# A change to a kernel

A Trainium2 kernel in raw Bass. Each change is traced through the code before it is run; then its result is given, and at the end why.

## The inputs

From the reference program:

~~~python
D_MODEL = 2048
BATCH = 1
SEQ = 512
DEPTH = 1
D_HEAD = 64
N_ATTN_HEADS = D_MODEL // 256
D_VALUE = 2 * D_HEAD
ATTN_WIDTH = N_ATTN_HEADS * D_VALUE
CONV_WIDTH = D_MODEL // 2
CONV_SIZE = 3
Q_BLOCK = 128
ROPE_THETA = 10000.0
NORM_EPS = 1e-5
DEEPNORM_ALPHA = (2.0 * DEPTH) ** 0.25
DEEPNORM_BETA = (8.0 * DEPTH) ** -0.25
SEG_WIDTHS = (ATTN_WIDTH, ATTN_WIDTH, ATTN_WIDTH, ATTN_WIDTH,
              CONV_WIDTH, CONV_WIDTH, CONV_WIDTH, CONV_WIDTH,
              D_MODEL, D_MODEL)
IN_WIDTH = sum(SEG_WIDTHS)
SEG_SPLITS = tuple(int(v) for v in np.cumsum(SEG_WIDTHS)[:-1])
kernel_name = "hybrid_diffattn_shortconv_gated_deepnorm"
_drawn_inputs = setup_inputs
def setup_inputs(seed: int = 0) -> dict:
    key = jax.random.key(seed)
    ks = jax.random.split(key, 20)
    f32 = jnp.float32
    L, D = DEPTH, D_MODEL
    nrm = lambda k, shape: jax.random.normal(k, shape, f32)
    x = nrm(ks[0], (BATCH, SEQ, D))
    c = nrm(ks[1], (BATCH, D))
    positions = jnp.broadcast_to(jnp.arange(SEQ, dtype=jnp.int32), (BATCH, SEQ))
    w_mod = nrm(ks[2], (L, D, 3 * D)) * (0.2 * D ** -0.5)
    b_mod = nrm(ks[3], (L, 3 * D)) * 0.02
    col_scale = jnp.concatenate([
        jnp.full((w,), DEEPNORM_BETA if i in (2, 6) else 1.0, f32)
        for i, w in enumerate(SEG_WIDTHS)])
    w_in = nrm(ks[4], (L, D, IN_WIDTH)) * (D ** -0.5) * col_scale
    lq1 = nrm(ks[5], (L, D_HEAD)) * 0.1
    lk1 = nrm(ks[6], (L, D_HEAD)) * 0.1
    lq2 = nrm(ks[7], (L, D_HEAD)) * 0.1
    lk2 = nrm(ks[8], (L, D_HEAD)) * 0.1
    subln_gain = 1.0 + 0.02 * nrm(ks[9], (L, D_VALUE))
    conv_w = nrm(ks[10], (L, CONV_SIZE, CONV_WIDTH)) * (CONV_SIZE ** -0.5)
    w_proj_a = nrm(ks[11], (L, ATTN_WIDTH, D)) * (DEEPNORM_BETA * ATTN_WIDTH ** -0.5)
    w_proj_b = nrm(ks[12], (L, CONV_WIDTH, D)) * (DEEPNORM_BETA * CONV_WIDTH ** -0.5)
    w_out = nrm(ks[13], (L, D, D)) * (DEEPNORM_BETA * D ** -0.5)
    ln_gain = 1.0 + 0.02 * nrm(ks[14], (L, D))
    ln_bias = 0.02 * nrm(ks[15], (L, D))
    return {"x": x, "c": c, "positions": positions, "w_mod": w_mod, "b_mod": b_mod,
            "w_in": w_in, "lambda_q1": lq1, "lambda_k1": lk1, "lambda_q2": lq2,
            "lambda_k2": lk2, "subln_gain": subln_gain, "conv_w": conv_w,
            "w_proj_a": w_proj_a, "w_proj_b": w_proj_b, "w_out": w_out,
            "ln_gain": ln_gain, "ln_bias": ln_bias}
def setup_inputs(seed=0):
    import zlib
    import numpy as np
    out = dict(_drawn_inputs(seed))
    spreads = {}
    factors = {'b_mod': 8.0,
     'lambda_q1': 200.0,
     'lambda_k1': 8.0,
     'lambda_q2': 8.0,
     'lambda_k2': 8.0,
     'subln_gain': 111.29,
     'conv_w': 4.026,
     'w_proj_a': 3.367,
     'w_proj_b': 4.109,
     'ln_gain': 21.425,
     'ln_bias': 21.331}
    for name, (base, spread) in spreads.items():
        noise = np.random.default_rng([zlib.crc32(name.encode()), seed]).standard_normal(out[name].shape)
        drawn = base * np.exp(spread * noise) if base else spread * noise
        out[name] = __import__('jax').numpy.asarray(drawn.astype(out[name].dtype))
    for name, factor in factors.items():
        out[name] = (out[name] * factor).astype(out[name].dtype)
    return out
~~~

## The kernel

This version passes the check below. Parts that the changes do not touch are left out, as marked.

~~~python
from contextlib import ExitStack
import itertools
import numpy as np
import concourse.bass as bass
from concourse import mybir
F32 = mybir.dt.float32
F32R = mybir.dt.float32r
I32 = mybir.dt.int32
ALU = mybir.AluOpType
ACT = mybir.ActivationFunctionType
AX = mybir.AxisListType
P = 128
D = 2048
T = 512
KT = D // P
HEADS = 8
DH = 64
SEG = 1024
NT = T // P
COLS = 512
GATE_A, GATE_B = 8 * SEG, 8 * SEG + D
EPS = 1e-5
ALPHA = 2.0 ** 0.25
LAMBDA_INIT = 0.8 - 0.6
BIG = 3.0e38
RAW_START = 4
BASE = 1
GROUPS = 8
G_COLS = 2 * P
MOD_CHUNKS = 4
MOD_STEPS = 4
SCALE_SLOTS = 8
SHIFT_SLOTS = 4
SHIFTS = D // COLS
SCALE_STEPS = GROUPS * MOD_CHUNKS * MOD_STEPS
Y_PARTS = (((0, 1024), (1024, 2048)),) * (NT - 1) + (((0, 1024), (1024, 1664), (1664, 2048)),)
Y_COUNT = tuple(itertools.accumulate(len(parts) for parts in Y_PARTS))
SHARED = 2
LEAD = 3
SLOTS = 4
HC_HALVES, HC_BLOCKS = 16, 2
MERGE_HALVES, MERGE_BLOCKS = 12, 2
OUT_HALVES, OUT_BLOCKS = 8, 1
MERGES = D // COLS
G2 = GROUPS * 2 + 2
Q0 = G2 + 8
HEAD0 = Q0 + 8
FIRST_BLOCKS = 2
G_TILES = 3
SPILLED = 12
ENDS = SPILLED // 4
A0, A_BLOCK0 = HEAD0 + HEADS * HC_HALVES - HC_HALVES // 2, FIRST_BLOCKS + HEADS * HC_BLOCKS
A_END0 = A0 + MERGE_HALVES
A_END_BLOCK = A_BLOCK0 + MERGE_BLOCKS
B0, B_BLOCK0 = A_END0 + 4 * ENDS, A_END_BLOCK + ENDS
BIAS_PIECES = 6
SHIFT_BEFORE = (G2 + 1, G2 + 4, G2 + 7, Q0 + 3)
O0, O_BLOCK0 = B0 + MERGES * MERGE_HALVES, B_BLOCK0 + MERGES * MERGE_BLOCKS
HALVES = O0 + (D // COLS) * OUT_HALVES
PHASE_TILES = ((3, 2), (1, 0))
SCORE_AT = {(0, 3): (0, 0), (0, 2): (1, 0), (1, 3): (2, 0), (1, 2): (3, 0),
            (0, 1): (0, 0), (0, 0): (0, 256), (1, 1): (1, 0), (1, 0): (1, 256)}
TURNED_AT = {3: (0, 0), 2: (1, 0), 0: (1, 384), 1: (2, 0)}
PROB_AT = {3: 0, 2: 512, 0: 896, 1: 1024}
PACKED = 1280
C_IDENT, C_MASK, C_FREQ, C_SIGN, C_WIDTH = 0, 128, 256, 257, 258
def constants():
    c = np.zeros((P, C_WIDTH), np.float32)
    c[:, C_IDENT:C_IDENT + P] = np.eye(P)
    q, k = np.meshgrid(np.arange(P), np.arange(P), indexing="ij")
    c[:, C_MASK:C_MASK + P] = np.where(k <= q, BIG, -BIG)
    freq = (10000.0 ** (-np.arange(0, DH, 2) / DH)).astype(np.float32)
    c[:, C_FREQ] = np.tile(freq, 4)
    c[:, C_SIGN] = np.where((np.arange(P) // 32) % 2 == 0, -1.0, 1.0)
    return c
def decoder_block(nc, x, xT, cT, positions, w_mod, b_mod, b_cols, w_in, lams, gain, conv_w, w_tail,
                  ln_gain, ln_bias, consts, out):
    ctx = ExitStack()
    with ctx:
        def sb(name, shape, dt=F32, scope=None):
            return (scope or ctx).enter_context(nc.sbuf_tensor(name, shape, dt))
        def sem(name):
            return ctx.enter_context(nc.semaphore(name))
        cst = sb("cst", [P, C_WIDTH])
        c_col = sb("c_col", [P, KT])
        b_col = sb("b_col", [P, 2 * KT])
# ... lines 87 to 101 left out
        raw = sb("raw", [P, 2, 4, COLS])
# ... lines 103 to 109 left out
        def stage(name_shapes):
            scope = ExitStack()
            made = [sb(n, s, d, scope) for n, s, d in name_shapes]
            scope.close()
            return made
# ... lines 115 to 145 left out
        acc = ctx.enter_context(nc.psum_tensor("acc", [P, 4, COLS], F32))
        sc = ctx.enter_context(nc.psum_tensor("sc", [P, 3, 512], F32))
        misc = ctx.enter_context(nc.psum_tensor("misc", [P, 512], F32))
        g_raw = nc.dram_tensor("g_raw", (SPILLED * P, T), F32, kind="Internal").ap().rearrange(
            "(n p) t -> p n t", p=P)
        def scale_in(c):
            at = (c % SCALE_SLOTS) * MOD_STEPS * G_COLS
            return w_mod_in[:, at:at + MOD_STEPS * G_COLS].rearrange("p (k c) -> p k c", k=MOD_STEPS)
        def shift_in(d):
            at = (d % SHIFT_SLOTS) * MOD_STEPS * COLS
            return w_mod_in[:, at:at + MOD_STEPS * COLS].rearrange("p (k c) -> p k c", k=MOD_STEPS)
        def scores(m, t, first, last):
            b, c0 = SCORE_AT[m, t]
            return misc[:, c0 + first:c0 + last] if b == 3 else sc[:, b, c0 + first:c0 + last]
        ident = cst[:, C_IDENT:C_IDENT + P]
        mask = cst[:, C_MASK:C_MASK + P]
        b_in = sem("b_in")
        small_in = sem("small_in")
        ones_set = sem("ones_set")
        c_in = sem("c_in")
        first_x = sem("first_x")
        first_raw = sem("first_raw")
        first_hi = sem("first_hi")
        first_lo = sem("first_lo")
        first_sums = sem("first_sums")
        b_ready = sem("b_ready")
        sums_ready = sem("sums_ready")
        x_landed = [sem(f"x_landed{g}") for g in range(GROUPS)]
        bias_in = sem("bias_in")
        sums_clear = sem("sums_clear")
        scale_landed = [sem(f"scale_landed{s}") for s in range(SCALE_SLOTS)]
        shift_landed = [sem(f"shift_landed{s}") for s in range(SHIFT_SLOTS)]
        mod_step = sem("mod_step")
        shift_ready = sem("shift_ready")
        u2_full = sem("u2_full")
        u2_lo_ready = sem("u2_lo_ready")
        sc_drained = sem("sc_drained")
        g_stored = [sem(f"g_stored{n}") for n in range(4)]
# ... lines 184 to 190 left out
        mod_ready = sem("mod_ready")
# ... lines 192 to 196 left out
        raw_landed = [sem("raw_landed0"), sem("raw_landed1")]
        hi_ready = sem("hi_ready")
        lo_ready = sem("lo_ready")
        half_done = sem("half_done")
# ... lines 201 to 228 left out
        step = sem("step")
# ... lines 230 to 233 left out
        SMALL = 5
        block = ctx.enter_context(nc.Block())
        @block.gpsimd
        def _(pool):
            def store(n, first, tiles, source):
                pool.dma_start(g_raw[:, first:first + tiles, :], source).then_inc(g_stored[n], 16)
            for n in range(4):
                pool.wait_ge(bank_drained[n], 1 + BASE)
# ... lines 242 to 249 left out
            def gate_piece(i, m):
                pool.wait_ge(gate_free, i * 4 + (m + 1))
                pool.dma_start(gate_in[:, :],
                               w_mod[bass.ds(i * (2 * P) + (m // 2) * P, P),
                                     2 * D + (m % 2) * (D // 2):2 * D + (m % 2 + 1) * (D // 2)]
                               ).then_inc(gate_landed, 16)
            def bias_piece(i, j):
                pool.wait_ge(bias_free, i * BIAS_PIECES + (j + 3))
                pool.dma_start(bias_w[:, :],
                               w_in[bass.ds(i * (2 * P) + (j // 3) * P, P),
                                    GATE_A + (j % 3) * COLS:GATE_A + (j % 3 + 1) * COLS]
                               ).then_inc(bias_landed, 16)
            pool.wait_ge(u2_lo_ready, KT)
            with pool.Fori(0, HEADS) as i:
                for m in range(4):
# ... lines 265 to 274 left out
        def _(sp):
            def wait_raw(i, per, u):
                sp.wait_ge(lo_ready, i * (2 * per) + (2 * (u - 1) + RAW_START))
            def head_unit(s, col, raw_slot):
                rows = w_in[s * 4 * P:(s + 1) * 4 * P, 0:4 * SEG]
                quarter(rows, col, raw_slot)
            def conv_unit(s, col, raw_slot):
                rows = w_in[s * 4 * P:(s + 1) * 4 * P, 4 * SEG:8 * SEG]
                quarter(rows, col, raw_slot)
            def quarter(rows, col, raw_slot, tiles=4):
                view = rows.rearrange("(k p) (g c) -> p k g c", p=P, g=4)
                for k in range(tiles):
                    sp.dma_start(raw[:, raw_slot, k, :].rearrange("p (g c) -> p g c", g=4),
                                 view[:, k, :, bass.ds(col, P)]).then_inc(raw_landed[raw_slot], 16)
            def first_tile(k):
                sp.dma_start(x_in[:, k, :], xT[k * P:(k + 1) * P, :]).then_inc(x_landed[0] if k else first_x, 16)
                row = w_in[k * P:(k + 1) * P, GATE_A:GATE_A + (4 + G_TILES) * P]
                landed, each = (raw_landed[0], 32) if k else (first_raw, 16)
                sp.dma_start(raw[:, 0, k, :], row[:, 0:COLS]).then_inc(landed, each)
                sp.dma_start(raw[:, 0, 2 + k, 0:G_TILES * P], row[:, COLS:COLS + G_TILES * P]).then_inc(landed, each)
            def scale_chunk(c):
                g, n = divmod(c, MOD_CHUNKS)
                if c >= SCALE_SLOTS:
                    sp.wait_ge(mod_step, MOD_STEPS * (c - SCALE_SLOTS + 1))
                if SCALE_SLOTS <= c < SCALE_SLOTS + MOD_CHUNKS:
                    sp.wait_ge(first_sums, c - SCALE_SLOTS + 1)
                rows = w_mod[n * MOD_STEPS * P:(n + 1) * MOD_STEPS * P, D + g * G_COLS:D + (g + 1) * G_COLS]
                sp.dma_start(scale_in(c), rows.rearrange("(k p) c -> p k c", p=P)
                             ).then_inc(scale_landed[c % SCALE_SLOTS], 16)
            def shift_chunk(d):
                j, n = divmod(d, MOD_CHUNKS)
                if d < SHIFT_SLOTS:
                    sp.wait_ge(mod_step, SCALE_STEPS - MOD_STEPS * (SCALE_SLOTS - 2 * d - 2))
                else:
                    sp.wait_ge(mod_step, SCALE_STEPS + MOD_STEPS * (d - SHIFT_SLOTS + 1))
                rows = w_mod[n * MOD_STEPS * P:(n + 1) * MOD_STEPS * P, j * COLS:(j + 1) * COLS]
                sp.dma_start(shift_in(d), rows.rearrange("(k p) c -> p k c", p=P)
                             ).then_inc(shift_landed[d % SHIFT_SLOTS], 16)
            def plain_unit(w, r, col, i, per, unit):
                wait_raw(i, per, unit)
                sp.dma_start(raw[:, unit % 2], w[r * 4 * P:(r + 1) * 4 * P, bass.ds(col, COLS)].rearrange(
                    "(k p) c -> p k c", p=P)).then_inc(raw_landed[unit % 2], 64)
            def x_pair(g):
                sp.dma_start(x_in[:, 2 * g:2 * g + 2, :],
                             xT[g * 2 * P:(g + 1) * 2 * P, :].rearrange("(k p) t -> p k t", p=P)
                             ).then_inc(x_landed[g], 16)
            def pair_unit(g):
                if g >= 2:
                    wait_raw(0, 0, g)
                rows = w_in[g * 2 * P:(g + 1) * 2 * P, GATE_A:GATE_A + (4 + G_TILES) * P].rearrange(
                    "(k p) c -> p k c", p=P)
                sp.dma_start(raw[:, g % 2, 0:2, :], rows[:, :, 0:COLS]).then_inc(raw_landed[g % 2], 32)
                sp.dma_start(raw[:, g % 2, 2:4, 0:G_TILES * P], rows[:, :, COLS:COLS + G_TILES * P]
                             ).then_inc(raw_landed[g % 2], 32)
            for n in range(MOD_CHUNKS):
                scale_chunk(n)
            first_tile(0)
            first_tile(1)
            for n in range(MOD_CHUNKS):
                scale_chunk(MOD_CHUNKS + n)
            x_pair(1)
            pair_unit(1)
            for g in range(2, GROUPS):
                scale_chunk(g * MOD_CHUNKS)
                scale_chunk(g * MOD_CHUNKS + 1)
                x_pair(g)
                scale_chunk(g * MOD_CHUNKS + 2)
                pair_unit(g)
                scale_chunk(g * MOD_CHUNKS + 3)
            wait_raw(0, 0, GROUPS)
            sp.dma_start(raw[:, 0, :, :].rearrange("p a (b c) -> p (a b) c", c=P),
                         w_in[:, GATE_A + (4 + G_TILES) * P:GATE_A + (5 + G_TILES) * P].rearrange(
                             "(k p) c -> p k c", p=P)).then_inc(raw_landed[0], 64)
            def gate_unit(r):
                plain_unit(w_in, r, GATE_A + 2 * COLS, 0, 0, G2 // 2 + r)
            def first_unit(r):
                wait_raw(0, 0, Q0 // 2 + r)
                head_unit(r, 0, (Q0 // 2 + r) % 2)
# ... lines 353 to 356 left out
            shift_chunk(3)
            sp.dma_start(cst[:, :], consts).then_inc(small_in, 16)
            sp.dma_start(sin[:, :].bitcast(I32), positions.broadcast_to([P, T])).then_inc(small_in, 16)
            sp.dma_start(conv_col[:, :], conv_w).then_inc(small_in, 16)
            sp.dma_start(gain_col[:, :], gain).then_inc(small_in, 16)
            sp.dma_start(lam_in[:, :, :].rearrange("p a d -> p (a d)"),
                         lams.broadcast_to([P, 4 * DH])).then_inc(small_in, 16)
# ... lines 364 to 408 left out
            for t in range(NT):
                for n, (c0, c1) in enumerate(Y_PARTS[t]):
                    sp.wait_ge(y_ready, Y_COUNT[t] - len(Y_PARTS[t]) + n + 1)
                    sp.dma_start(out[t * P:(t + 1) * P, c0:c1], res[:, t, c0:c1]).then_inc(stored, 16)
            sp.wait_ge(stored, 16 * Y_COUNT[-1])
        @block.scalar
        def _(act):
            def copy(dst, src):
                return act.activation(dst, src, ACT.Copy)
            def round_raw(f, i, per):
                unit = f // 2
                act.wait_ge(raw_landed[unit % 2], i * (16 * per) + 64 * (unit // 2 + 1))
                width = G_TILES * P if f < 2 * GROUPS and f % 2 else COLS
                copy(w_hi[:, f % SLOTS, :, 0:width],
                     raw[:, unit % 2, 2 * (f % 2):2 * (f % 2) + 2, 0:width]).then_inc(hi_ready, 1)
            def round_at(first, i, per, s):
                act.wait_ge(half_done, i * per + (first + s - LEAD + BASE))
                round_raw(first + s, i, per)
            def drain_head(i, z_done):
# ... lines 428 to 435 left out
                copy(v_f[:, :], acc[:, 2, :]).then_inc(bank_drained[2], 1)
                act.wait_ge(half_done, z_done)
                copy(z_a[:, :], acc[:, 3, :])
                act.activation(e_a[:, :], acc[:, 3, :], ACT.Exp, scale=-1.0
                               ).then_inc(bank_drained[3], 1)
                for n, (plain, turned) in enumerate(((q_raw, q_rot), (k_raw, k_rot))):
# ... lines 442 to 445 left out
                    ins.then_inc(qk_swapped, 1)
            act.dma_start(c_col[:, :], cT).then_inc(c_in, 16)
            act.dma_start(b_col[:, :], b_cols).then_inc(b_in, 16)
            act.sem_inc(rms_ready, BASE)
            act.wait_ge(ones_set, 1)
            act.wait_ge(b_in, 16)
            act.activation(b_col[:, KT:2 * KT], b_col[:, KT:2 * KT], ACT.Identity, bias=one_col[:, 0:1]
                           ).then_inc(b_ready, 1)
            def scaled_hi(k):
                act.activation(act_hi[:, k, :], x_in[:, k, :], ACT.Identity,
                               scale=mod[:, KT + k:KT + k + 1]).then_inc(u_ready, 1)
            for k in range(2):
                act.wait_ge(mod_ready, k + 1)
                act.wait_ge(x_landed[0] if k else first_x, 16)
                scaled_hi(k)
                for f in range(2):
                    width = G_TILES * P if f else COLS
                    if k:
                        act.wait_ge(raw_landed[0], 64)
                    else:
                        act.wait_ge(first_raw, 32)
                    copy(w_hi[:, f, k, 0:width], raw[:, 0, 2 * f + k, 0:width]).then_inc(hi_ready if k else first_hi, 1)
            round_raw(2, 0, 0)
            round_raw(3, 0, 0)
            for g in range(1, GROUPS):
                act.wait_ge(mod_ready, g + 2)
                act.wait_ge(x_landed[g], 16)
                for k in (2 * g, 2 * g + 1):
                    scaled_hi(k)
                for f in (2 * g + 2, 2 * g + 3):
                    round_at(f, 0, 0, 0)
            def drain_gates(block, last):
                dst = gate[:, :].rearrange("p (n t) -> p n t", n=4) if block == 0 else g_out
                if block:
                    act.wait_ge(g_stored[1], 16)
                    act.wait_ge(g_stored[2], 16)
                for n in range(4):
                    if n < 3:
                        act.wait_ge(bank_full[n], block + 1)
                    else:
                        act.wait_ge(half_done, last + 1 + BASE)
                    copy(dst[:, n, :], acc[:, n, :]).then_inc(bank_drained[n], 1)
            def add_shift(p):
                act.wait_ge(shift_ready, p // 2 + 1)
                act.wait_ge(half_done, G2 + p + 1 + BASE)
                for k in (2 * p, 2 * p + 1):
                    for dst in (act_hi, x_in):
                        ins = act.activation(dst[:, k, :], x_in[:, k, :], ACT.Identity,
                                             scale=mod[:, KT + k:KT + k + 1], bias=mod[:, k:k + 1])
                    ins.then_inc(u2_full, 1)
            round_at(G2, 0, 0, 0)
            drain_gates(0, 2 * GROUPS - 2)
            round_at(G2, 0, 0, 1)
            act.wait_ge(half_done, 2 * GROUPS + BASE)
            for n in range(G_TILES):
                ins = copy(g_out[:, n, :], sc[:, n, :])
            ins.then_inc(sc_drained, 1)
            round_at(G2, 0, 0, 2)
            round_at(G2, 0, 0, 3)
            act.wait_ge(half_done, G2 + BASE)
            copy(g_out[:, G_TILES, :], misc[:, :]).then_inc(o_drained, 1)
            round_at(G2, 0, 0, 4)
            add_shift(0)
# ... lines 509 to 589 left out
            for s in range(MERGE_HALVES):
                round_at(A0, 0, 0, s + LEAD)
                if s == 7:
                    for n in range(4):
                        if n < 3:
                            act.wait_ge(bank_full[n], A_BLOCK0 + 1)
                        else:
                            act.wait_ge(half_done, A0 + 8 + BASE)
                        act.wait_ge(y_split, HEADS)
                        act.activation(h[:, SPILLED + n, :], acc[:, n, :], ACT.Sigmoid
# ... lines 600 to 609 left out
            def merge_b(i, last=False):
                for s in range(MERGE_HALVES):
                    round_at(B0, i, MERGE_HALVES, s + LEAD)
                    if s == 7:
                        act.wait_ge(y_split, 2 * HEADS)
                        for n in range(4):
# ... lines 616 to 618 left out
                            else:
                                act.wait_ge(half_done, i * MERGE_HALVES + (B0 + 8 + BASE))
                            act.activation(sig_b[:, n, :], acc[:, n, :], ACT.Sigmoid
                                           ).then_inc(bank_drained[n], 1)
                    if last and s > 7:
                        act.wait_ge(half_done, O0 - 4 + BASE)
                        for k in range(3 * (s - 8), 3 * (s - 8) + 3):
                            copy(act_hi[:, k, :], h[:, k, :]).then_inc(h_hi_ready, 1)
# ... lines 627 to 629 left out
            for k in range(KT - 4, KT):
                act.wait_ge(h_ready, k + 1 + BASE)
                copy(act_hi[:, k, :], h[:, k, :]).then_inc(h_hi_ready, 1)
            act.wait_ge(half_done, O0 + BASE)
            act.wait_ge(h_split, KT)
            act.dma_start(res[:, :, :], x.rearrange("(t p) d -> p t d", p=P)).then_inc(late_in, 16)
            act.dma_start(ln_g[:, :], ln_gain.broadcast_to([P, D])).then_inc(late_in, 16)
# ... lines 637 to 643 left out
            for n in range(2):
                f = O0 + last * OUT_HALVES + SHARED + SLOTS + n
                act.wait_ge(raw_landed[(f // 2) % 2], 64 * (f // 4 + 1))
                copy(w_end_hi[:, n], raw[:, (f // 2) % 2, 2 * n:2 * n + 2, :]).then_inc(hi_ready, 1)
            for t in range(NT):
                act.wait_ge(var_ready, t + 1)
# ... lines 650 to 652 left out
        def _(dve):
            count = [0, 0]
            def own(ins):
                ins.then_inc(step, 1)
                count[1] += 1
            def settle(i=0, per=0):
                dve.wait_ge(step, i * per + (count[0] + count[1]))
            def close(per, times=1):
                assert per == count[1], (per, count)
                count[0] += per * times
                count[1] = 0
            def lo_half(first, i, per, s):
                dve.wait_ge(hi_ready, i * per + (first + s + 1))
                f = first + s
                width = G_TILES * P if f < 2 * GROUPS and f % 2 else COLS
                ins = dve.tensor_tensor(w_lo[:, f % SLOTS, :, 0:width],
                                        raw[:, (f // 2) % 2, 2 * (f % 2):2 * (f % 2) + 2, 0:width],
                                        w_hi[:, f % SLOTS, :, 0:width].bitcast(F32), ALU.subtract)
                ins.then_inc(lo_ready, 1)
            for events in (qk_ready, ya_done, yb_done, p_ready, h_ready, *bank_drained):
                dve.sem_inc(events, BASE)
            dve.sem_inc(lo_ready, RAW_START)
            dve.sem_inc(gate_free, 1)
            dve.sem_inc(bias_free, 3)
            own(dve.memset(eps_col[:, :], EPS))
            dve.memset(one_col[:, :], 1.0).then_inc(ones_set, 1)
            dve.wait_ge(c_in, 16)
            def sum_chunk(q, n, rows, width, sums):
                for a in range(MOD_STEPS):
                    e = MOD_STEPS * (MOD_CHUNKS * q + n) + a
                    dst = mod_sum[:, q % 2, a % sums, 0:width]
                    scale = c_col[:, MOD_STEPS * n + a:MOD_STEPS * n + a + 1]
                    if n == 0 and a < sums:
                        if q >= 2:
                            dve.wait_ge(mod_reduced, q - 1)
                        dve.tensor_scalar(dst, rows[:, a, :], scale, None, ALU.mult).then_inc(mod_step, 1)
                    else:
                        dve.wait_ge(mod_step, e + 1 - sums)
                        dve.scalar_tensor_tensor(dst, rows[:, a, :], scale, dst, ALU.mult, ALU.add
                                                 ).then_inc(mod_step, 1)
            def first_sums_of_tile_1(n):
                dve.wait_ge(scale_landed[n], 16)
                sum_chunk(0, n, scale_in(n)[:, :, P:2 * P], P, 2)
            def scale_sums(g, n):
                c = MOD_CHUNKS * g + n
                dve.wait_ge(scale_landed[c % SCALE_SLOTS], 16 * (c // SCALE_SLOTS + 1))
                sum_chunk(g, n, scale_in(c), G_COLS, 2)
                if n == MOD_CHUNKS - 1:
                    dve.wait_ge(mod_step, MOD_STEPS * MOD_CHUNKS * (g + 1))
                    both = mod_sum[:, g % 2, 0, 0:G_COLS], mod_sum[:, g % 2, 1, 0:G_COLS]
                    dve.tensor_tensor(both[0], both[0], both[1], ALU.add).then_inc(sums_ready, 1)
            def shift_sums(d):
                j, n = divmod(d, MOD_CHUNKS)
                dve.wait_ge(shift_landed[d % SHIFT_SLOTS], 16 * (d // SHIFT_SLOTS + 1))
                sum_chunk(GROUPS + j, n, shift_in(d), COLS, 1)
                if n == MOD_CHUNKS - 1:
                    dve.wait_ge(mod_step, MOD_STEPS * MOD_CHUNKS * (GROUPS + j + 1))
                    dve.sem_inc(sums_ready, 1)
            def scale_columns(cols, sums):
                dve.wait_ge(b_ready, 1)
                dve.tensor_tensor(mod[:, KT + cols.start:KT + cols.stop], sums,
                                  b_col[:, KT + cols.start:KT + cols.stop], ALU.add).then_inc(mod_ready, 1)
            def pair_columns(g):
                dve.wait_ge(mod_reduced, g + 1)
                scale_columns(slice(2 * g, 2 * g + 2), misc[:, 2 * g:2 * g + 2])
            def shift_columns(j):
                dve.wait_ge(b_in, 16)
                dve.wait_ge(mod_reduced, GROUPS + j + 1)
                four = slice(4 * j, 4 * j + 4)
                ins = dve.tensor_tensor(mod[:, four], sc[:, 0, four], b_col[:, four], ALU.add)
                ins.then_inc(shift_ready, 1)
            def tile_lo(k):
                dve.wait_ge(u_ready, k + 1)
                dve.scalar_tensor_tensor(act_lo[:, k, :], x_in[:, k, :], mod[:, KT + k:KT + k + 1],
                                         act_hi[:, k, :].bitcast(F32), ALU.mult, ALU.subtract
                                         ).then_inc(u_lo_ready, 1)
            def scaled_lo(g):
                dve.wait_ge(x_landed[g], 16)
                dve.wait_ge(mod_ready, g + 2)
                for k in (2 * g, 2 * g + 1):
                    tile_lo(k)
            def first_tile(k):
                dve.wait_ge(x_landed[0] if k else first_x, 16)
                dve.wait_ge(mod_ready, k + 1)
                tile_lo(k)
                for f in range(2):
                    width = G_TILES * P if f else COLS
                    dve.wait_ge(hi_ready if k else first_hi, f + 1)
                    dve.tensor_tensor(w_lo[:, f, k, 0:width], raw[:, 0, 2 * f + k, 0:width],
                                      w_hi[:, f, k, 0:width].bitcast(F32), ALU.subtract
                                      ).then_inc(lo_ready if k else first_lo, 1)
            def shifted_lo(p):
                for k in (2 * p, 2 * p + 1):
                    dve.wait_ge(u2_full, k + 1)
                    dve.tensor_tensor(act_lo[:, k, :], x_in[:, k, :], act_hi[:, k, :].bitcast(F32),
                                      ALU.subtract).then_inc(u2_lo_ready, 1)
            def lambda_dots():
                own(dve.tensor_tensor(lam_in[:, 0, :], lam_in[:, 0, :], lam_in[:, 1, :], ALU.mult))
                own(dve.tensor_tensor(lam_in[:, 2, :], lam_in[:, 2, :], lam_in[:, 3, :], ALU.mult))
                settle()
                own(dve.tensor_reduce(lam_dot[:, 0:1], lam_in[:, 0, :], AX.X, ALU.add))
                dve.tensor_reduce(lam_dot[:, 1:2], lam_in[:, 2, :], AX.X, ALU.add).then_inc(lam_sem, 1)
            ang, turns = gate[:, 0:T], gate[:, T:2 * T]
            def angles():
                own(dve.tensor_copy(ang, sin[:, :].bitcast(I32)))
                settle()
                own(dve.tensor_scalar(ang, ang, cst[:, C_FREQ:C_FREQ + 1], None, ALU.mult))
                settle()
# ... lines 761 to 774 left out
                dve.tensor_scalar(table[:, :], table[:, :], -3.1415925, None, ALU.max).then_inc(trig_ready, 1)
            own(dve.memset(cos[:, 0:P], 1.0 / P))
            settle()
            own(dve.tensor_copy(mean_mat[:, :], cos[:, 0:P]))
            for n in range(MOD_CHUNKS):
                first_sums_of_tile_1(n)
            dve.wait_ge(first_sums, MOD_CHUNKS)
            scale_columns(slice(0, 1), sc[:, 0, 0:1])
            dve.wait_ge(mod_reduced, 1)
            scale_columns(slice(1, 2), misc[:, 1:2])
            for k in range(2):
                first_tile(k)
            for n in range(MOD_CHUNKS):
                scale_sums(1, n)
            lo_half(2, 0, 0, 0)
            pair_columns(1)
            scaled_lo(1)
            lo_half(3, 0, 0, 0)
            scale_sums(2, 0)
            scale_sums(2, 1)
            scale_sums(2, 2)
            lo_half(4, 0, 0, 0)
            lo_half(5, 0, 0, 0)
            scale_sums(2, 3)
            for g in range(2, GROUPS - 1):
                scale_sums(g + 1, 0)
                pair_columns(g)
                scale_sums(g + 1, 1)
                scaled_lo(g)
                lo_half(2 * g + 2, 0, 0, 0)
                scale_sums(g + 1, 2)
                lo_half(2 * g + 3, 0, 0, 0)
                scale_sums(g + 1, 3)
            def lo_g(s):
                lo_half(G2, 0, 0, s)
            def lo_q(s):
                lo_half(Q0, 0, 0, s)
# ... lines 812 to 877 left out
            own(dve.tensor_scalar(sin[:, :], sin[:, :], cst[:, C_SIGN:C_SIGN + 1], None, ALU.mult))
            dve.wait_ge(u2_lo_ready, KT)
            own(dve.memset(prod[:, 0:2], 0.0))
            own(dve.memset(bias_acc[:, :], 0.0))
# ... lines 882 to 884 left out
            def bias_sum(i, j):
                dst = bias_acc[:, (j % 3) * COLS:(j % 3 + 1) * COLS]
                dve.wait_ge(bias_landed, i * (16 * BIAS_PIECES) + 16 * (j + 1))
                dve.wait_ge(bias_free, i * BIAS_PIECES + (j + 1))
                dve.scalar_tensor_tensor(dst, bias_w[:, :], mod[:, bass.ds(i * 2 + j // 3, 1)], dst,
                                         ALU.mult, ALU.add).then_inc(bias_free, 1)
            HC_STEPS = 26
            def rotate(i, settle_hc):
                dve.wait_ge(o_done, i + BASE)
                for n, (plain, turned, dst) in enumerate(((q_raw, q_rot, q_f), (k_raw, k_rot, k_f))):
                    dve.wait_ge(qk_swapped, i * 2 + n + 1)
                    own(dve.tensor_tensor(plain[:, :], plain[:, :], cos[:, :], ALU.mult))
                    own(dve.tensor_tensor(turned[:, :], turned[:, :], sin[:, :], ALU.mult))
                    settle_hc()
                    dve.tensor_tensor(dst[:, :], plain[:, :], turned[:, :], ALU.add).then_inc(qk_ready, 1)
# ... lines 900 to 1001 left out
            def split_y(y):
                for k in range(HEADS):
                    own(dve.tensor_copy(y_hi[:, k, :], y[:, k, :]))
                for k in range(HEADS):
                    dve.wait_ge(step, count[0] + count[1] - HEADS + 1 + k)
                    dve.tensor_tensor(y_lo[:, k, :], y[:, k, :], y_hi[:, k, :].bitcast(F32), ALU.subtract
                                      ).then_inc(y_split, 1)
            def gate_a(first_tile, full, full3, sigmoids=None):
                for n in range(4):
                    if n < 3:
                        dve.wait_ge(bank_full[n], full)
                    else:
                        dve.wait_ge(half_done, full3)
                    if sigmoids is not None:
                        dve.wait_ge(bank_drained[n], sigmoids)
                    else:
                        dve.wait_ge(sig_ready, first_tile + n + 1)
                    tile = h[:, first_tile + n, :]
                    dve.tensor_tensor(tile, acc[:, n, :], tile, ALU.mult).then_inc(bank_drained[n], 1)
# ... lines 1021 to 1045 left out
            def h_lo(k):
                dve.wait_ge(h_hi_ready, k + 1)
                dve.tensor_tensor(act_lo[:, k, :], h[:, k, :], act_hi[:, k, :].bitcast(F32), ALU.subtract
                                  ).then_inc(h_split, 1)
            def merge_b(i, last=False):
# ... lines 1051 to 1063 left out
                for n in range(4):
                    dve.wait_ge(bank_drained[n], i * 2 + (B_BLOCK0 + 2 + BASE))
                    tile = h[:, bass.ds(i * 4 + n, 1), :].rearrange("p a t -> p (a t)")
                    dve.tensor_tensor(tile, tile, sig_b[:, n, :], ALU.add).then_inc(h_ready, 1)
            with dve.Fori(0, MERGES - 1) as i:
                merge_b(i)
# ... lines 1070 to 1072 left out
            OUT_STEPS = 2 * NT
            def residual(i, tiles, base):
                cols = bass.ds(i * COLS, COLS)
                for t in tiles:
                    if t < 3:
                        dve.wait_ge(bank_full[t], i + (O_BLOCK0 + 1))
                    else:
                        dve.wait_ge(half_done, i * OUT_HALVES + (O0 + OUT_HALVES + BASE))
                    dve.wait_ge(h_split, KT)
                    dve.tensor_tensor(gated[:, t, :], acc[:, t, :], gate[:, cols], ALU.mult
                                      ).then_inc(bank_drained[t], 1)
# ... lines 1084 to 1088 left out
                for t in tiles:
                    dve.wait_ge(step, base + (count[0] + count[1] - (len(tiles) - 1)))
                    own(dve.bn_stats(stats[:, t, bass.ds(i, 1), :].rearrange("p a b -> p (a b)"),
                                     res[:, t, cols]))
# ... lines 1093 to 1105 left out
            for t in range(NT):
# ... lines 1107 to 1116 left out
                for c0, c1 in Y_PARTS[t]:
                    dve.scalar_tensor_tensor(res[:, t, c0:c1], res[:, t, c0:c1], rstd[:, t:t + 1],
                                             ln_b[:, c0:c1], ALU.mult, ALU.add).then_inc(y_ready, 1)
        @block.tensor
        def _(pe):
            def three(dst, a_hi, a_lo, b_hi, b_lo, first, last):
                pe.matmul(dst, a_hi, b_hi, start=first, stop=False)
                pe.matmul(dst, a_hi, b_lo, start=False, stop=False)
                return pe.matmul(dst, a_lo, b_hi, start=False, stop=last)
            def half(first, i, per, s, block0, blocks, at, n_halves, m_hi, m_lo, tokens=False):
                pe.wait_ge(lo_ready, i * per + (first + s + 1 + RAW_START))
                slot = (first + s) % SLOTS
                for n in range(4):
                    if at == 0:
                        pe.wait_ge(bank_drained[n], i * blocks + block0 + BASE)
                    for kk in range(2):
                        k = 2 * at + kk
                        cols = slice(n * P, (n + 1) * P)
                        ends = at == 0 and kk == 0, at == n_halves - 1 and kk == 1
                        if tokens:
                            ins = three(acc[:, n, :], m_hi[:, k, cols], m_lo[:, k, cols],
                                        w_hi[:, slot, kk, :], w_lo[:, slot, kk, :], *ends)
                        else:
                            ins = three(acc[:, n, :], w_hi[:, slot, kk, cols], w_lo[:, slot, kk, cols],
                                        m_hi[:, k, :], m_lo[:, k, :], *ends)
                    if n == 3:
                        ins.then_inc(half_done, 1)
                    elif at == n_halves - 1:
                        ins.then_inc(bank_full[n], 1)
            def gate_half(g):
                f = 2 * g + 1
                pe.wait_ge(lo_ready, f + 1 + RAW_START)
                for n in range(G_TILES):
                    cols = slice(n * P, (n + 1) * P)
                    for kk in range(2):
                        k = 2 * g + kk
                        ins = three(sc[:, n, :], w_hi[:, f % SLOTS, kk, cols], w_lo[:, f % SLOTS, kk, cols],
                                    act_hi[:, k, :], act_lo[:, k, :], k == 0, k == KT - 1)
                ins.then_inc(half_done, 1)
            for events in (v_turned, o_done, p_turned, scores_done, half_done):
                pe.sem_inc(events, BASE)
            pe.wait_ge(ones_set, 1)
            def reduce_sums(q, tiles, dst):
                pe.wait_ge(sums_ready, q)
                for n in range(tiles):
                    ins = pe.matmul(dst[:, n:n + 1], mod_sum[:, q % 2, 0, n * P:(n + 1) * P],
                                    one_col[:, :], start=True, stop=True)
                ins.then_inc(mod_reduced, 1)
            def first_columns():
                for n in range(MOD_CHUNKS):
                    pe.wait_ge(scale_landed[n], 16)
                    for a in range(MOD_STEPS):
                        e = MOD_STEPS * n + a
                        ins = pe.matmul(sc[:, 0, 0:1], scale_in(n)[:, a, 0:P], c_col[:, e:e + 1],
                                        start=(e == 0), stop=(e == KT - 1))
                    ins.then_inc(first_sums, 1)
                pe.wait_ge(mod_step, MOD_CHUNKS * MOD_STEPS)
                for a in range(2):
                    ins = pe.matmul(misc[:, 1:2], mod_sum[:, 0, a, 0:P], one_col[:, :], start=(a == 0), stop=(a == 1))
                ins.then_inc(mod_reduced, 1)
            def first_products(k, f, dst):
                pe.wait_ge(u_lo_ready, k + 1)
                pe.wait_ge(lo_ready if k else first_lo, (RAW_START if k else 0) + f + 1)
                for n, bank in enumerate(dst):
                    cols = slice(n * P, (n + 1) * P)
                    if f == 0 and k == 0:
                        pe.wait_ge(bank_drained[n], BASE)
                    ins = three(bank, w_hi[:, f, k, cols], w_lo[:, f, k, cols], act_hi[:, k, :], act_lo[:, k, :],
                                k == 0, False)
                if k:
                    ins.then_inc(half_done, 1)
            acc_banks = [acc[:, n, :] for n in range(4)]
            sc_banks = [sc[:, n, :] for n in range(G_TILES)]
            pe.wait_ge(c_in, 16)
            first_columns()
            first_products(0, 0, acc_banks)
            first_products(0, 1, sc_banks)
            first_products(1, 0, acc_banks)
            for g in range(1, GROUPS):
                reduce_sums(g, 2, misc[:, 2 * g:2 * g + 2])
                if g == 1:
                    first_products(1, 1, sc_banks)
                else:
                    gate_half(g - 1)
                pe.wait_ge(u_lo_ready, 2 * g + 2)
                half(0, 0, 0, 2 * g, 0, 0, g, 8, act_hi, act_lo)
            gate_half(GROUPS - 1)
            for a in range(2):
                f = G2 - 2 + a
                pe.wait_ge(lo_ready, f + 1 + RAW_START)
                tile_hi = w_hi[:, f % SLOTS].rearrange("p a (b c) -> p (a b) c", c=P)
                tile_lo = w_lo[:, f % SLOTS].rearrange("p a (b c) -> p (a b) c", c=P)
                for kk in range(8):
                    k = 8 * a + kk
                    ins = three(misc[:, :], tile_hi[:, kk, :], tile_lo[:, kk, :],
                                act_hi[:, k, :], act_lo[:, k, :], k == 0, k == KT - 1)
                ins.then_inc(half_done, 1)
            for f in range(G2, HEAD0):
                if f in SHIFT_BEFORE:
# ... lines 1216 to 1325 left out
def kernel(x, c, positions, w_mod, b_mod, w_in, lambda_q1, lambda_k1, lambda_q2, lambda_k2,
# ... lines 1327 to 1348 left out
    ins, sent = {}, {}
    for name, v in arrays.items():
        v = np.ascontiguousarray(v)
        sent[f"in_{name}"] = v
        ins[name] = nc.dram_tensor(f"in_{name}", v.shape, mybir.dt.from_np(v.dtype), kind="ExternalInput").ap()
    out = nc.dram_tensor("out", (T, D), F32, kind="ExternalOutput").ap()
# ... lines 1355 to 1358 left out
~~~

## The check

Each version is built for the chip and then run in the instruction-level simulator with its race detector on. The run must end, and the outputs must be finite and agree with the reference within bounds. A version can fail by a data race, a semaphore race, a deadlock, NaN or inf, wrong values, a read of memory that it has not written, or a refusal by the build. The simulator fills memory that was never written with NaN and refuses most reads of bytes that still belong to an earlier tile. The race detector takes semaphore waits and drains, with what follows from them, as order. Queue order serves between TensorE's matmuls and transposes, except in the row-tile case below; on another engine it does not order a compute instruction's write after an earlier compute instruction's read, whatever the distance. It also counts as data races, when nothing orders them, two engines on one PSUM bank and 32-partition quadrant, reads included; two matmuls from different row tiles of one tiling mode into one bank and quadrant; and two Pool instructions in which different Q7 cores both read or both write the same 16 partitions, the cores being counted from each operand's start partition. A wait on an engine's compute instruction covers its earlier compute instructions. Most reads of SBUF or PSUM bytes last written under another tensor's name are refused, padding included.

## Change 1, to the kernel above

~~~diff
--- before.py
+++ after.py
@@ -32,7 +32,8 @@
 SCALE_SLOTS = 8
 SHIFT_SLOTS = 4
 SHIFTS = D // COLS
-SCALE_STEPS = GROUPS * MOD_CHUNKS * MOD_STEPS
+DIRECT = 1
+SCALE_STEPS = (GROUPS * MOD_CHUNKS - DIRECT) * MOD_STEPS
 Y_PARTS = (((0, 1024), (1024, 2048)),) * (NT - 1) + (((0, 1024), (1024, 1664), (1664, 2048)),)
 Y_COUNT = tuple(itertools.accumulate(len(parts) for parts in Y_PARTS))
 SHARED = 2
@@ -164,10 +165,11 @@
         ones_set = sem("ones_set")
         c_in = sem("c_in")
         first_x = sem("first_x")
-        first_raw = sem("first_raw")
+        first_raw = [sem(f"first_raw{n}") for n in range(2)]
         first_hi = sem("first_hi")
         first_lo = sem("first_lo")
         first_sums = sem("first_sums")
+        direct_sums = sem("direct_sums")
         b_ready = sem("b_ready")
         sums_ready = sem("sums_ready")
         x_landed = [sem(f"x_landed{g}") for g in range(GROUPS)]
@@ -289,15 +291,19 @@
             def first_tile(k):
                 sp.dma_start(x_in[:, k, :], xT[k * P:(k + 1) * P, :]).then_inc(x_landed[0] if k else first_x, 16)
                 row = w_in[k * P:(k + 1) * P, GATE_A:GATE_A + (4 + G_TILES) * P]
-                landed, each = (raw_landed[0], 32) if k else (first_raw, 16)
-                sp.dma_start(raw[:, 0, k, :], row[:, 0:COLS]).then_inc(landed, each)
-                sp.dma_start(raw[:, 0, 2 + k, 0:G_TILES * P], row[:, COLS:COLS + G_TILES * P]).then_inc(landed, each)
+                for n, (c0, c1) in enumerate(((0, COLS), (COLS, (4 + G_TILES) * P))):
+                    sp.dma_start(raw[:, 0, 2 * n + k, 0:c1 - c0], row[:, c0:c1]
+                                 ).then_inc(raw_landed[0] if k else first_raw[n], 32 if k else 16)
             def scale_chunk(c):
                 g, n = divmod(c, MOD_CHUNKS)
-                if c >= SCALE_SLOTS:
-                    sp.wait_ge(mod_step, MOD_STEPS * (c - SCALE_SLOTS + 1))
-                if SCALE_SLOTS <= c < SCALE_SLOTS + MOD_CHUNKS:
-                    sp.wait_ge(first_sums, c - SCALE_SLOTS + 1)
+                before = c - SCALE_SLOTS
+                if 0 <= before < MOD_CHUNKS:
+                    sp.wait_ge(first_sums, before + 1)
+                    sp.wait_ge(mod_step, MOD_STEPS * (before + 1))
+                elif MOD_CHUNKS <= before < MOD_CHUNKS + DIRECT:
+                    sp.wait_ge(direct_sums, 1)
+                elif before >= MOD_CHUNKS + DIRECT:
+                    sp.wait_ge(mod_step, MOD_STEPS * (before + 1 - DIRECT))
                 rows = w_mod[n * MOD_STEPS * P:(n + 1) * MOD_STEPS * P, D + g * G_COLS:D + (g + 1) * G_COLS]
                 sp.dma_start(scale_in(c), rows.rearrange("(k p) c -> p k c", p=P)
                              ).then_inc(scale_landed[c % SCALE_SLOTS], 16)
@@ -329,12 +335,17 @@
             for n in range(MOD_CHUNKS):
                 scale_chunk(n)
             first_tile(0)
+            scale_chunk(MOD_CHUNKS)
             first_tile(1)
-            for n in range(MOD_CHUNKS):
+            for n in range(1, MOD_CHUNKS):
                 scale_chunk(MOD_CHUNKS + n)
             x_pair(1)
             pair_unit(1)
-            for g in range(2, GROUPS):
+            for n in range(MOD_CHUNKS):
+                scale_chunk(2 * MOD_CHUNKS + n)
+            x_pair(2)
+            pair_unit(2)
+            for g in range(3, GROUPS):
                 scale_chunk(g * MOD_CHUNKS)
                 scale_chunk(g * MOD_CHUNKS + 1)
                 x_pair(g)
@@ -463,7 +474,7 @@
                     if k:
                         act.wait_ge(raw_landed[0], 64)
                     else:
-                        act.wait_ge(first_raw, 32)
+                        act.wait_ge(first_raw[f], 16)
                     copy(w_hi[:, f, k, 0:width], raw[:, 0, 2 * f + k, 0:width]).then_inc(hi_ready if k else first_hi, 1)
             round_raw(2, 0, 0)
             round_raw(3, 0, 0)
@@ -677,12 +688,14 @@
             own(dve.memset(eps_col[:, :], EPS))
             dve.memset(one_col[:, :], 1.0).then_inc(ones_set, 1)
             dve.wait_ge(c_in, 16)
-            def sum_chunk(q, n, rows, width, sums):
+            def steps_before(q):
+                return MOD_STEPS * (MOD_CHUNKS * q - (DIRECT if q > 1 else 0))
+            def sum_chunk(q, n, rows, width, sums, first=0):
                 for a in range(MOD_STEPS):
-                    e = MOD_STEPS * (MOD_CHUNKS * q + n) + a
+                    e = steps_before(q) + MOD_STEPS * (n - first) + a
                     dst = mod_sum[:, q % 2, a % sums, 0:width]
                     scale = c_col[:, MOD_STEPS * n + a:MOD_STEPS * n + a + 1]
-                    if n == 0 and a < sums:
+                    if n == first and a < sums:
                         if q >= 2:
                             dve.wait_ge(mod_reduced, q - 1)
                         dve.tensor_scalar(dst, rows[:, a, :], scale, None, ALU.mult).then_inc(mod_step, 1)
@@ -696,9 +709,9 @@
             def scale_sums(g, n):
                 c = MOD_CHUNKS * g + n
                 dve.wait_ge(scale_landed[c % SCALE_SLOTS], 16 * (c // SCALE_SLOTS + 1))
-                sum_chunk(g, n, scale_in(c), G_COLS, 2)
+                sum_chunk(g, n, scale_in(c), G_COLS, 2, DIRECT if g == 1 else 0)
                 if n == MOD_CHUNKS - 1:
-                    dve.wait_ge(mod_step, MOD_STEPS * MOD_CHUNKS * (g + 1))
+                    dve.wait_ge(mod_step, steps_before(g + 1))
                     both = mod_sum[:, g % 2, 0, 0:G_COLS], mod_sum[:, g % 2, 1, 0:G_COLS]
                     dve.tensor_tensor(both[0], both[0], both[1], ALU.add).then_inc(sums_ready, 1)
             def shift_sums(d):
@@ -706,7 +719,7 @@
                 dve.wait_ge(shift_landed[d % SHIFT_SLOTS], 16 * (d // SHIFT_SLOTS + 1))
                 sum_chunk(GROUPS + j, n, shift_in(d), COLS, 1)
                 if n == MOD_CHUNKS - 1:
-                    dve.wait_ge(mod_step, MOD_STEPS * MOD_CHUNKS * (GROUPS + j + 1))
+                    dve.wait_ge(mod_step, steps_before(GROUPS + j + 1))
                     dve.sem_inc(sums_ready, 1)
             def scale_columns(cols, sums):
                 dve.wait_ge(b_ready, 1)
@@ -715,6 +728,12 @@
             def pair_columns(g):
                 dve.wait_ge(mod_reduced, g + 1)
                 scale_columns(slice(2 * g, 2 * g + 2), misc[:, 2 * g:2 * g + 2])
+            def add_direct_sums():
+                dve.wait_ge(b_ready, 1)
+                dve.wait_ge(direct_sums, 1)
+                own(dve.tensor_tensor(b_col[:, KT + 2:KT + 4], misc[:, 2 * KT:2 * KT + 2], b_col[:, KT + 2:KT + 4],
+                                      ALU.add))
+                settle()
             def shift_columns(j):
                 dve.wait_ge(b_in, 16)
                 dve.wait_ge(mod_reduced, GROUPS + j + 1)
@@ -784,18 +803,17 @@
             scale_columns(slice(1, 2), misc[:, 1:2])
             for k in range(2):
                 first_tile(k)
-            for n in range(MOD_CHUNKS):
+            for n in range(DIRECT, MOD_CHUNKS):
                 scale_sums(1, n)
+            add_direct_sums()
+            pair_columns(1)
             lo_half(2, 0, 0, 0)
-            pair_columns(1)
             scaled_lo(1)
             lo_half(3, 0, 0, 0)
-            scale_sums(2, 0)
-            scale_sums(2, 1)
-            scale_sums(2, 2)
+            for n in range(MOD_CHUNKS):
+                scale_sums(2, n)
             lo_half(4, 0, 0, 0)
             lo_half(5, 0, 0, 0)
-            scale_sums(2, 3)
             for g in range(2, GROUPS - 1):
                 scale_sums(g + 1, 0)
                 pair_columns(g)
@@ -1188,8 +1206,19 @@
             acc_banks = [acc[:, n, :] for n in range(4)]
             sc_banks = [sc[:, n, :] for n in range(G_TILES)]
             pe.wait_ge(c_in, 16)
+            def direct_columns():
+                for k in range(2):
+                    for n in range(DIRECT):
+                        pe.wait_ge(scale_landed[MOD_CHUNKS + n], 16)
+                        for a in range(MOD_STEPS):
+                            e = MOD_STEPS * n + a
+                            ins = pe.matmul(misc[:, 2 * KT + k:2 * KT + k + 1],
+                                            scale_in(MOD_CHUNKS + n)[:, a, k * P:(k + 1) * P], c_col[:, e:e + 1],
+                                            start=(e == 0), stop=(e == DIRECT * MOD_STEPS - 1))
+                ins.then_inc(direct_sums, 1)
             first_columns()
             first_products(0, 0, acc_banks)
+            direct_columns()
             first_products(0, 1, sc_banks)
             first_products(1, 0, acc_banks)
             for g in range(1, GROUPS):
~~~

### Trace

1. The diff, in its order.
- Constants: `DIRECT = 1`; `SCALE_STEPS` goes from 128 to (32 - 1) * 4 = 124.
- Semaphores: `first_raw` becomes a pair; `direct_sums` is new.
- SP `first_tile`: same four row transfers, with each k = 0 part on its own `first_raw[n]`.
- SP `scale_chunk`: new reuse waits for the eight slots of `w_mod_in`.
- SP order: chunk 4 moves between the two first tiles; group 2's four chunks precede `x_pair(2)` and `pair_unit(2)`; the loop starts at 3.
- ACT: waits on `first_raw[f]` at 16.
- DVE `sum_chunk`, `scale_sums`, `shift_sums`: numbering through `steps_before`, with chunk 4 skipped.
- DVE `add_direct_sums`: reads `misc[:, 32:34]` and updates `b_col[:, 18:20]`.
- DVE order: the new add, then `pair_columns(1)` before `lo_half(2)`; group 2 sums are kept together.
- PE `direct_columns`: reads slot 4 and `c_col`, writes `misc[:, 32:34]`, increments `direct_sums`.

2. `mod_step` numbering. `steps_before(0)` = 0, `steps_before(1)` = 16, `steps_before(2)` = 4*(8-1) = 28, `steps_before(8)` = 124. Group 0 makes increments 1..16, and group 1 handles n = 1, 2, 3, giving e = 16..27. At n = 1, a = 0 and 1 take `tensor_scalar`, which initialises both halves of `mod_sum[:, 1]`. At a = 2, e = 18 waits for 17, so e = 16, the writer of the same half, is done. The final add waits for 28. Group 2 starts at e = 28 behind `mod_reduced` 1, which comes after PE's read of `mod_sum[:, 0]`. The last scale group ends at 124, which equals `SCALE_STEPS`. The counts agree.

3. Is a slot reused too early?
- Chunk 8 waits for `first_sums` 1 and `mod_step` 4, so both readers of slot 0 are done.
- Chunk 11 waits for 4 and 16.
- Chunk 12 has before = 4 and waits for `direct_sums` 1. Slot 4's only reader is PE, whose last matmul of `direct_columns` carries that increment.
- Chunk 13 has before = 5 and waits for 4*(6-1) = 20, exactly the end of chunk 5.
- Chunk 31 has before = 23 and waits for 92, the end of chunk 23.
- Shift chunk 0 waits for 124 - 24 = 100 and covers slots 0 and 1, held by chunks 24 and 25; chunk 25 ends at 4*25 = 100.

These reuses are ordered.

4. First raw parts. f = 0 reads `raw[:, 0, 0]` and f = 1 reads `raw[:, 0, 2]`. The SP loop writes `2 * n + k` with k = 0, so planes 0 and 2 go to `first_raw[0]` and `first_raw[1]`. For k = 1 both parts add 32 to `raw_landed[0]`, and ACT waits for 64. Each increment is met only in full, so no partial DMA count can satisfy a wait.

5. Could the new order deadlock? SP's chunks 8..11 need group 0's sums and `first_columns`, which depend only on chunks 0..3 and `c_in`. `pair_unit(2)` waits `lo_ready` >= 6, reached by DVE's `first_tile(1)`. PE's `direct_columns` needs `scale_landed[4]` at 16, from a chunk issued right after `first_tile(0)`. DVE's wait on `direct_sums` comes after DVE has supplied `u_lo_ready` 1 and `first_lo` 1, which PE needs to reach `direct_columns`. DVE's `pair_columns(1)` needs `mod_reduced` 2; PE gets there with `u_lo_ready` 2, `first_lo` 2, `lo_ready` 5 and `sums_ready` 1, all produced before it. No cycle appears.

6. Operands and values. `direct_columns` uses columns 32 and 33 of `misc`, inside 512. Column 0's group closes after four matmuls (e = 0..3) before column 1's start matmul, so clearing the bank's written bits loses nothing. Chunk 4 is group 1, n = 0, whose rows match `c_col` columns 0..3. DVE adds one PSUM and one SBUF input into `b_col[:, 18:20]`. `b_ready` orders ACT's earlier update of that range, and `settle()` orders the later read in `pair_columns(1)`. The sum is complete: chunk 4 through the bias, chunks 5..7 through `misc[:, 2:4]`. The extra `own` adds one to `count[1]`; the later `close` calls on this straight-line part are left out.

7. The `misc` bank before the new matmuls. DVE reads `misc[:, 1:2]` in `scale_columns(slice(1, 2), ...)`, then issues `tile_lo(0)` with `u_lo_ready` 1. PE's `first_products(0, 0, ...)` waits `u_lo_ready` 1 before `direct_columns`. A wait on that DVE instruction covers the earlier read, so this pair is ordered.

8. The `misc` bank after the new matmuls. DVE's order is:
- `scale_sums(1, 3)`, ending in `.then_inc(sums_ready, 1)`, value 1;
- `add_direct_sums()`: wait `b_ready`, wait `direct_sums`, read `misc[:, 2 * KT:2 * KT + 2]`, `settle()`;
- `pair_columns(1)`.

PE's order is `direct_columns()`, `first_products(0, 1, ...)`, `first_products(1, 0, ...)`, then `reduce_sums(1, 2, misc[:, 2:4])`. Does any PE wait cover the DVE read before `reduce_sums` writes `misc`? `first_products(0, 1)` waits `u_lo_ready` 1 and `first_lo` 2. `first_products(1, 0)` waits `u_lo_ready` 2 and `lo_ready` 5. All of these come from DVE's `first_tile` calls, before the read. `reduce_sums(1)` waits `pe.wait_ge(sums_ready, q)` with q = 1, and that increment is on the DVE instruction just before `add_direct_sums`. None covers the read.

9. Could the opposite direction order the pair, with the read after the write? DVE first waits for `mod_reduced` 2 inside `pair_columns(1)`, after the read. `direct_sums` 1 covers only PE's matmuls up to column 33. So the DVE read of columns 32..33 and the PE write of columns 2..3 are unordered both ways. Both cover all 128 partitions of the single `misc` bank. The Trainium skill's PSUM page says such a pairing of TensorE write and VectorE read on one bank and quadrant is a collision even on disjoint columns. The timing is close too: `sums_ready` 1 releases PE exactly as DVE goes on to the read.

10. Does the fault recur? For g >= 2, `pair_columns(g)` reads before `scale_sums(g + 1, 3)` raises `sums_ready` to g + 1, and `reduce_sums(g + 1)` waits for it. For g = 1, `pair_columns(1)` precedes `scale_sums(2, 3)` likewise. Only the new read lacks such an edge.

11. Weighing. Slot reuse, step counts, raw semaphores and arithmetic close. The certain fault is the unordered access to `misc` between `add_direct_sums` on VectorE and `reduce_sums(1, ...)` on TensorE. The hidden `close` call is the only smaller doubt. The forecast is a data race, a PSUM bank conflict.

Verdict before the run: it fails with a data race (chance of passing: 4 in 100).

### Result

The version failed with a data race.

~~~text
PsumBankConflict: PSUM bank conflict (core 0): PE WRITE(misc) and the earlier DVE READ(misc) both use PSUM bank 7, partitions 0-31, and nothing orders them: the earlier instruction is DVE instruction #42 and engine PE is only synchronized with DVE instructions through #41.
Prior Instruction I-1669 : DVE TensorTensor wait:S[direct_sums]>=1 out=[dt.float32@b_col_set+18:[[32, 128], [1, 2]]] in=[dt.float32@misc_set+32:[[512, 128], [1, 2]], dt.float32@b_col_set+18:[[32, 128], [1, 2]]] op=AluOpType.add  update:S[step]++1
Current Instruction I-3413 :  PE Matmult wait:S[sums_ready]>=1 out=[dt.float32@misc_set+2:[[512, 128], [1, 1]]] in=[dt.float32@cols3_set+2:[[3, 128], [1, 1]], dt.float32@mod_sum_set+1024:[[2048, 128], [1, 128]]] start_tensor_calc=True stop_tensor_calc=True tile_size=(128, 128) tile_position=(0, 0) 
~~~

## Trying a fix

Steps 8 and 9 found this fault: the message's DVE #42 reads `misc` columns 32..33 in `add_direct_sums`, while PE's write at column 2 follows `sums_ready` 1, covering DVE only through #41. The read must precede that increment, so the call moves before `scale_sums(1, 3)`.

~~~diff
--- before.py
+++ after.py
@@ -804,7 +804,8 @@
             for k in range(2):
                 first_tile(k)
-            for n in range(DIRECT, MOD_CHUNKS):
+            for n in range(DIRECT, MOD_CHUNKS - 1):
                 scale_sums(1, n)
             add_direct_sums()
+            scale_sums(1, MOD_CHUNKS - 1)
             pair_columns(1)
             lo_half(2, 0, 0, 0)
~~~

`sums_ready` 1 now sits on a DVE instruction after the read, so PE's existing wait covers it. No count changes. The earlier wait on `direct_sums` needs only chunk 4 and the products of tile 0, which DVE has already fed, so no cycle arises. `settle()` still precedes `pair_columns(1)`. The remaining risk is a second fault that the first one hid, perhaps in a left-out part; the traced counts and reuses speak against it. Chance of passing: 90 in 100.

The patched version passed the check.

The pass confirms that the moved read closes the conflict and that no count broke; the patched version was not run on a chip. The edge is real, so the fault is cured. Given up is an overlap: the last chunk's sums now wait for `direct_sums`. "The read must precede that increment" is too strong: a PE wait on the add's `step` increment would serve. "needs only chunk 4" omits `first_columns()`, already past.

## Why change 1 failed

Two engines on one PSUM bank and quadrant need an order, whatever their columns: so the check and the PSUM page. Before the change, no VectorE read of `misc` stood between the increment and `reduce_sums(1, ...)`.

A chip would be exposed too: the page reports `PSUM_COLLISION`, status 1004 and mostly wrong data for the reader on overlap. Nothing kept the unpatched accesses apart, so overlap is possible (not run).

The trace in hindsight. The forecast was right, by the real cause. Step 8 decided it, step 9 closed the opposite direction, and step 10 showed that the `pair_columns` reads for g = 1 to 6 come before a later `sums_ready` value.

For g = 7 step 10 claims too much, since there is no `scale_sums(8, 3)`. That read is covered another way: ACT waits for `mod_ready` 9 before `scaled_hi(14)`, and PE waits for `u_lo_ready` 16 before its next products into `misc`. The call `pair_columns(7)` itself lies in left-out lines.

Step 5 says too little where chunks 8..11 "depend only on chunks 0..3 and `c_in`": PE also waits for `ones_set` before `first_columns()`. DVE raises it before any of its own waits, so there is still no cycle.

The recount agrees on 124 scale steps; `mod_step` 28 before group 2; waits of 20, 92 and 100 for chunk 13, chunk 31 and shift chunk 0; and `lo_ready` 6 for `pair_unit(2)`.

Step 6 left the later `close` calls open because they are not printed. The patched version keeps the one added `own` and passes, so its count suits them.

To carry over. When an access to a shared PSUM bank is added, check that waits order it, one way or the other, against each access of another engine to the same bank and 32-partition quadrant, whatever the columns and reads included. A VectorE read placed just after the increment on which TensorE's next write to the same bank and quadrant waits is not covered by that wait; it needs to move before the increment, to be ordered by another wait, or to use another bank or quadrant than the write.
